# Transformer block with MLA and forget-gate attention, gated merge, output projection

A Trainium2 kernel in Tile, and a series of changes to it. Each change is traced through the code, then its result is given.

The kernel normalises and transposes the tokens, then runs 16 attention stages, alternating forget-gate (`br` 1) and MLA (`br` 0) head pairs, and finally merges the gated branches and projects them. Weights arrive by DMA as raw tiles through `wload`. They are split into high and low parts (F32R, or F16 after a power-of-two scale per weight tile in `Halved`) and multiplied in three TensorE passes that accumulate in PSUM. ScalarE writes the high parts and the exponentials, GpSimd or VectorE the low parts, VectorE the row peaks and reciprocals. PE follows code order under `manual_schedule`; Tile supplies all semaphores and gives each tag its slots. Each stage interleaves its own scores with a `fill` list that computes the next stage's projections, and `sets` names the weights prepared ahead.

## The inputs

The reference program's inputs, by name, type and shape:

~~~text
x: float32 [1, 512, 1024]
meta_tokens: float32 [16, 1024]
pre_norm_g: float32 [1, 1024]
w_in: float32 [1, 1024, 7600]
fox_forget_b: float32 [1, 16]
mla_q_norm_g: float32 [1, 256]
mla_kv_norm_g: float32 [1, 128]
w_uq: float32 [1, 256, 1536]
w_ukv: float32 [1, 128, 2048]
w_br_mla: float32 [1, 1024, 1024]
w_br_fox: float32 [1, 1024, 1024]
w_out: float32 [1, 1024, 1024]
post_norm_g: float32 [1, 1024]
~~~

## The kernel

This version passes the check below. Parts that the changes do not touch are left out, as marked.

~~~python
import math
from contextlib import ExitStack, nullcontext
import numpy as np
import concourse.bass as bass
import concourse.tile as tile
from concourse import mybir
from concourse.masks import make_identity
from concourse._compat import with_exitstack
F32 = mybir.dt.float32
F32R = mybir.dt.float32r
F16 = mybir.dt.float16
BF16 = mybir.dt.bfloat16
I32 = mybir.dt.int32
AF = mybir.ActivationFunctionType
ALU = mybir.AluOpType
AX = mybir.AxisListType
PSUM = bass.MemoryType.PSUM
DRAM = bass.MemoryType.DRAM
D = 1024
S = 512
META = 16
L = S + META
NH = 16
KD = D // 128
EPS = 1e-6
R_Q = 256
R_KV = 128
NOPE = 64
ROPE = 32
HD = 64
THETA = 10000.0
O_CQ, O_ZM, O_FQ, O_FK, O_FV, O_F, O_ZF, O_GA, O_GB = 0, 416, 1440, 2464, 3488, 4512, 4528, 5552, 6576
NSM = R_Q + R_KV + ROPE + NH
SC_MLA = 1.0 / math.sqrt(NOPE + ROPE)
SC_FOX = 4.0 / math.sqrt(HD)
NEG = -1.0e30
PSCALE = 512.0
GRP = ((0, 1, 2), (3,))
SF_STEP = 272
PN_STEP = 5
HALF = 272
CUT = 240
ROW = 64
ROW16 = 32
def f32(ap):
    return ap.bitcast(F32)
@with_exitstack
def block_kernel(ctx: ExitStack, tc: tile.TileContext, x, meta_tokens, pre_norm_g, w_in, fox_forget_b,
# ... lines 49 to 58 left out
    const = ctx.enter_context(tc.tile_pool(name="const", bufs=1))
    dram = ctx.enter_context(tc.tile_pool(name="dram", bufs=1, space=DRAM))
    ident = const.tile([128, 128], F32, tag="ident", name="ident")
    make_identity(nc, ident)
    eps_t = const.tile([128, 32], F32, tag="eps", name="eps_t")
    nc.gpsimd.memset(eps_t[:, 0:1], EPS)
    nc.gpsimd.memset(eps_t[:, 1:2], 4.0 * EPS)
    uTh, uTl = [const.tile([128, KD, L], F32R, tag=f"token{n}", name=n) for n in ("uTh", "uTl")]
    hTh, hTl = (const.tile([128, KD, ROW16 + L - META], F16, tag=f"token{n}", name=n)[:, :, ROW16 - META :] for n in ("hTh", "hTl"))
    spread = const.tile([128, 128], BF16, tag="spread", name="spread")
    nc.gpsimd.memset(spread, 2.0 ** -14)
    su = const.tile([128, 16], F32, tag="su", name="su")
    padp = ctx.enter_context(tc.tile_pool(name="padp", bufs=1, side="right"))
    pad = padp.tile([128, 40], F32, tag="pad", name="pad")
    c_dram = dram.tile([NH, L], F32, tag="cdram", name="c_dram")
    qpe_dram = dram.tile([NH, 2, 2, 16, S], F32, tag="qpedram", name="qpe_dram")
    wp = ctx.enter_context(tc.tile_pool(name="wp", bufs=3))
    UP = 16
    uid = [0]
    written, sums_out = [False], []
    behind, lead, exps, held, first, halved, lowered = [], [], [], [], [], {}, {}
    def dma(out, src, start=None):
        with tc.issue_after(sums_out[0]) if written[0] and sums_out else nullcontext():
            ins = (start or nc.sync.dma_start)(out=out, in_=src)
        if written[0]:
            tc.keep_in_program_order(ins)
        return ins.ins
    def mm(*a, **k):
        nc.tensor.matmul(*a, **k)
    def tps(*a):
        nc.tensor.transpose(*a)
    def split_lo(eng, lo, src, hi):
        return eng.tensor_tensor(out=lo, in0=src, in1=f32(hi), op=ALU.subtract)
    loads, more = [0], [None]
    def wload(srcs, room=None):
        uid[0] += 1
        u = uid[0]
        loads[0] += 1
        if room is not None:
            raw = room()
        elif more[0] is not None and loads[0] % 5 > 2:
            raw = more[0].tile([128, 1024], F32, tag="wraw2", name=f"wraw{u}")
        else:
            raw = wp.tile([128, 1024], F32, tag="wraw", name=f"wraw{u}")
        n = 0
        parts = []
        for src in srcs:
            dims = src.shape[1:]
            w = int(np.prod(dims))
            names = "abcd"[: len(dims)]
            pat = f"p ({' '.join(names)}) -> p {' '.join(names)}"
            rv = raw[:, n : n + w].rearrange(pat, **{c: d for c, d in zip(names, dims)})
            dma(rv, src)
            parts.append((n, w))
            n += w
        return u, raw, parts, n
    low = [nc.gpsimd]
    def room_of(u, up=0):
        w = wp.tile([128, 2112], F32R, tag="w", name=f"w{u}")
        return [w[:, o + up : o + up + 1024] for o in (0, 1024)]
    def wsplit(ld, up=0):
        u, raw, parts, n = ld
        wh, wl = room_of(u, up)
        with tc.issue_after(behind[0]) if behind else nullcontext(), tc.high_priority(offset=first[0]) if first else nullcontext():
            nc.scalar.copy(wh[:, :n], raw[:, :n])
        with tc.issue_after(held[0]) if held else nullcontext():
            split_lo(low[0], wl[:, :n], raw[:, :n], wh[:, :n])
        return [(wh[:, o : o + w], wl[:, o : o + w]) for o, w in parts]
    def wunit(srcs):
        return wsplit(wload(srcs))
    def weights(srcs, wrap, up=0):
        st = {}
        def load():
            if "l" not in st:
                st["l"] = wload(srcs())
        def get():
            load()
            return wrap(wsplit(st["l"], up))
        get.load = load
        return get
    scp = ctx.enter_context(tc.tile_pool(name="scp", bufs=6))
    scale_bank = [None]
    def scales(ws):
        st = {}
        def peak(j):
            raw = ws[j].load()[1]
            if "sc" not in st:
                st["sc"] = scp.tile([128, 16], F32, tag="sc", name=f"sc{ws[0].src and uid[0]}")
            mp = st["sc"][:, 0:2].bitcast(BF16)[:, j : j + 1]
            tc.keep_in_program_order(nc.vector.tensor_reduce(out=mp, in_=raw, op=ALU.max, axis=AX.X, apply_absolute_value=True))
        def run_():
            if "done" in st:
                return
            st["done"] = True
            for w in ws:
                w.peak()
            sc, n = st["sc"], len(ws)
            ps = scale_bank[0](f"scale{uid[0]}")[:, 0:n]
            mm(ps, spread, sc[:, 0:2].bitcast(BF16)[:, 0:n], start=True, stop=True)
            t, inv, r = (sc[:, o : o + n] for o in (3, 7, 11))
            with tc.high_priority(offset=200):
                nc.vector.tensor_scalar(out=t.bitcast(I32), in0=ps.bitcast(I32), scalar1=0x7F800000, scalar2=0x00800000,
                                        op0=ALU.bitwise_and, op1=ALU.bitwise_or)
                nc.vector.reciprocal(inv, t)
                nc.gpsimd.tensor_scalar(out=r, in0=t, scalar1=su[:, 5:6], scalar2=1.0, op0=ALU.mult, op1=ALU.mult)
            for j, w in enumerate(ws):
                w.s, w.r = inv[:, j : j + 1], r[:, j : j + 1]
        for j, w in enumerate(ws):
            w.scale, w.at = run_, j
            w.lift = lambda j=j: peak(j)
    class Halved:
        def __init__(self, src, room=None):
            self.src, self.room, self.ld, self.seen, self.scale, self.made = src, room, None, False, None, None
        def load(self):
            if self.ld is None:
                self.ld = wload([self.src()], self.room)
            return self.ld
        def peak(self):
            if not self.seen:
                self.seen = True
                self.lift()
        def __call__(self):
            if self.made is not None:
                return self.made
            if self.scale is None:
                scales([self])
            self.scale()
            u, raw, parts, n = self.ld
            room = wp.tile([128, 2112], F32R, tag="w", name=f"w{u}")
            hi, lo = (room.bitcast(F16)[:, o : o + 1024] for o in (0, 1024))
            with tc.issue_after(behind[0]) if behind else nullcontext(), tc.high_priority(offset=first[0]) if first else nullcontext():
                nc.scalar.activation(hi, raw, AF.Copy, scale=self.s)
            with tc.issue_after(held[0]) if held else nullcontext():
                if low[0] is nc.vector:
                    nc.vector.scalar_tensor_tensor(out=lo, in0=raw, scalar=self.s, in1=hi, op0=ALU.mult, op1=ALU.subtract)
                else:
                    whole_ = f32(room[:, 1024:2048])
                    nc.gpsimd.tensor_scalar(out=whole_, in0=raw, scalar1=self.s, scalar2=1.0, op0=ALU.mult, op1=ALU.mult)
                    nc.gpsimd.tensor_tensor(out=lo, in0=whole_, in1=hi, op=ALU.subtract)
            self.made = by_k((hi, lo), KD)
            return self.made
    def by_k(part, nk):
        h, l = (t.rearrange("p (k f) -> p k f", k=nk) for t in part)
        return (lambda k: h[:, k, :]), (lambda k: l[:, k, :])
    def passes(ps, wh, wl, ah, al, nk, sl):
        n = 0
        for k in range(nk):
            for w, a in ((wh, ah), (wh, al), (wl, ah)):
                mm(ps, w(k), a(k)[:, sl], start=(n == 0), stop=(n == 3 * nk - 1))
                n += 1
    thp = ctx.enter_context(tc.tile_pool(name="thp", bufs=5, side="right"))
    cctx = ExitStack()
    cqk = cctx.enter_context(tc.tile_pool(name="cqk", bufs=1))
    cTh, cTl = (cqk.tile([128, 3, ROW + L - META], F32R, tag=n, name=n)[:, :, ROW - META :] for n in ("cTh", "cTl"))
    accp = ctx.enter_context(tc.tile_pool(name="accp", bufs=3, space=PSUM))
    def acc(name):
        return accp.tile([128, 512], F32, tag="acc", name=name)
    ths = {}
    def unit(name, getw, act, nk, sls, done, banks=None):
        st = {}
        out = []
        def prep():
            if "w" not in st:
                st["w"] = getw()
            return True
# ... lines 224 to 226 left out
                def fn(i=i, sl=sl, k=k, n=n):
                    if "b" not in st:
                        st["b"] = prep()
                        for load in getattr(out[0][1], "nxt", ()):
                            load()
                    if k == 0:
                        st["ps"] = (banks or acc)(f"{name}{i}")
                    ps = st["ps"][:, :n]
                    (wh, wl), (ah, al) = st["w"], act(k)
                    for q, (w, a) in enumerate(((wh, ah), (wh, al), (wl, ah))):
                        mm(ps, w(k), a[:, sl], start=(k == 0 and q == 0), stop=(k == nk - 1 and q == 2))
                    if k == nk - 1:
                        done(i, ps)
# ... lines 240 to 247 left out
    REAL = [slice(META, L)]
    ALLT = [slice(0, HALF), slice(HALF, L)]
    def u_act(k):
        return hTh[:, k, :], hTl[:, k, :]
    def cq_act(k):
        return cTh[:, k, :], cTl[:, k, :]
    def ckv_act(k):
        return cTh[:, 2, :], cTl[:, 2, :]
    def win_w(off, i, room=None):
        return Halved(lambda: win[:, :, off + 128 * i : off + 128 * i + 128], room)
    def run(steps):
        for _, fn in steps:
            fn()
    fctx = ExitStack()
    hlp = fctx.enter_context(tc.tile_pool(name="hlp", bufs=2))
    fx = fctx.enter_context(tc.tile_pool(name="fx", bufs=1))
    KP = [fx.tile([128, L], F32R, tag=n, name=n) for n in ("KPH", "KPL")]
    nc.vector.memset(f32(KP[1]), 0.0)
    hls = {}
    def hl_done(key, n, w, getw=None):
        def done(i, ps):
            if i == 0:
                hls[key] = hlp.tile([128, 2, n], F32R, tag=f"hl{key[0]}", name="hl" + "".join(map(str, key)))
# ... lines 271 to 280 left out
    def q_fox(pr):
        w = win_w(O_FQ, pr)
        return unit(f"fq{pr}", w, u_act, KD, REAL, hl_done(("q", 1, pr), S, S, w))
    def k_fox(pr):
        w = win_w(O_FK, pr)
        return unit(f"fk{pr}", w, u_act, KD, ALLT, hl_done(("k", 1, pr), L, HALF, w), keybank[0])
    lctx = ExitStack()
    with ExitStack() as ph:
        pa = ph.enter_context(tc.tile_pool(name="pa", bufs=2))
        pa1 = ph.enter_context(tc.tile_pool(name="pa1", bufs=1))
        pal = lctx.enter_context(tc.tile_pool(name="pal", bufs=1, side="right"))
        ppt = ph.enter_context(tc.tile_pool(name="ppt", bufs=2, space=PSUM))
        pps = ph.enter_context(tc.tile_pool(name="pps", bufs=2, space=PSUM, side="right"))
        warm = pa1.tile([1, 16], F32, tag="warm", name="warm")
# ... lines 295 to 297 left out
        def load_h(t):
            pool, tag = (wp, "wraw") if t < 3 else (pa, "ht")
            hts[t] = pool.tile([128, D], F32, tag=tag, name=f"ht{t}")
# ... lines 301 to 308 left out
        g8 = pa1.tile([KD, 128], F32, tag="g8", name="g8")
        nc.sync.dma_start(g8, pre_norm_g[0].rearrange("(k p) -> k p", p=128))
        gcol = pa1.tile([128, KD], F32, tag="gcol", name="gcol")
        load_h(1)
        wsh = pa1.tile([128, KD, NSM], F32R, tag="wsh", name="wsh")
        wsl = pa1.tile([128, KD, NSM], F32R, tag="wsl", name="wsl")
        wsr = []
        nsm0 = NSM - NH
        for c in range(4):
            r = pa.tile([128, 2, NSM], F32, tag="wsr", name=f"wsr{c}", bufs=4)
# ... lines 319 to 321 left out
        def small_hi(c, copy):
            return copy(wsh[:, 2 * c : 2 * c + 2, :], wsr[c])
        def small_lo(c, eng):
            cs = slice(2 * c, 2 * c + 2)
            return eng.tensor_tensor(out=wsl[:, cs, :], in0=wsr[c], in1=f32(wsh[:, cs, :]), op=ALU.subtract)
        for t in (2, 4, 3):
            load_h(t)
        gq = pa1.tile([128, R_Q + R_KV], F32, tag="gq", name="gq")
        nc.sync.dma_start(gq[:, 0:R_Q], mla_q_norm_g[0:1].broadcast_to([128, R_Q]))
        nc.sync.dma_start(gq[:, R_Q:], mla_kv_norm_g[0:1].broadcast_to([128, R_KV]))
        rt = pa1.tile([128, 5, 4, 16], F32, tag="rt", name="rt")
        nc.sync.dma_start(rt, rope_tok)
        fb = pa1.tile([NH, 1], F32, tag="fb", name="fb")
        nc.sync.dma_start(fb, fox_forget_b.rearrange("a h -> h a"))
        fa = pal.tile([NH, 3, L], F32, tag="fa", name="fa")
        nc.gpsimd.memset(fa[:, 2], 0.0)
        fT = thp.tile([128, L], F32, tag="th", name="fT")[0:NH]
        def rstd(dst, ss, n, epsc, rows, pin=lambda ins: ins):
            pin(nc.scalar.activation(dst, ss, AF.Sqrt, bias=eps_t[:rows, epsc : epsc + 1], scale=1.0 / n))
            pin(nc.vector.reciprocal(dst, dst))
        nc.vector.tensor_reduce(out=su[0:KD, 8:9].bitcast(BF16)[:, 0:1], in_=g8, op=ALU.max, axis=AX.X, apply_absolute_value=True)
        hns, sts, pts0, squared = {}, {}, {}, {}
        def squares(t, pin):
            rows = 128 if t < 4 else META
            ht = hts[t]
            hn = hns[t] = pa.tile([128, D], F32, tag="hn", name=f"hn{t}", bufs=3)
            st1 = sts[t] = pa.tile([128, 16], F32, tag="st1", name=f"st1_{t}")
# ... lines 349 to 363 left out
        def turn(t, which=range(2)):
            rows = 128 if t < 4 else META
            for half in which:
                pt = acc(f"pt{t}_{half}").rearrange("p (a b) -> p a b", a=4) if t in (1, 4) else \
                    ppt.tile([128, 4, 128], F32, tag="pt", name=f"pt{t}_{half}")
                pts0[t, half] = pt
                for kk in range(4):
                    k = 4 * half + kk
                    tps(pt[:, kk, :rows], hns[t][:rows, 128 * k : 128 * k + 128], ident[:rows, :rows])
        def turned(t, lo, ks, pin):
            rows, d0 = (128, META + 128 * t) if t < 4 else (META, 0)
            for k in ks:
# ... lines 376 to 382 left out
        def turned_all(t):
            rows, d0 = (128, META + 128 * t) if t < 4 else (META, 0)
            for half in range(2):
                um = pa.tile([128, 4, 16], F32, tag="um", name=f"um{t}_{half}")
# ... lines 387 to 392 left out
                nc.gpsimd.tensor_tensor(out=hTl[:, ks, ts], in0=um, in1=hTh[:, ks, ts], op=ALU.subtract)
        def widened(t, half, lo):
            ks, ts = slice(4 * half, 4 * half + 4), slice(META + 128 * t, META + 128 * t + 128)
            if lo:
# ... lines 397 to 399 left out
        def narrowed(t):
            ts = slice(META + 128 * t, META + 128 * t + 128)
            rest = pa.tile([128, D], F32, tag="hn", name=f"rest{t}", bufs=3).rearrange("p (k s) -> p k s", k=KD)
# ... lines 403 to 406 left out
        def small(t, which, ks=range(KD)):
            d0, q0 = (META + 128 * t, 0) if t < 4 else (0, R_Q)
            if t not in psms:
                psms[t] = acc("psm4") if t == 4 else pps.tile([128, 512], F32, tag="psm", name=f"psm{t}")
# ... lines 411 to 417 left out
        def back(t):
            rows, d0, q0 = (128, META + 128 * t, 0) if t < 4 else (META, 0, R_Q)
            psm = psms[t]
            sm = pa.tile([128, NSM], F32, tag="sm", name=f"sm{t}")
            st2 = pa.tile([128, 16], F32, tag="st2", name=f"st2_{t}")
# ... lines 423 to 427 left out
            tm = [pa.tile([128, 2, 16], F32, tag="tm", name=f"tm{t}"), psm[:, NSM : NSM + 32].rearrange("p (c f) -> p c f", c=2)]
# ... lines 429 to 440 left out
        def latent(t, sm):
            rows, d0, q0 = (128, META + 128 * t, 0) if t < 4 else (META, 0, R_Q)
            k0 = R_Q + R_KV
            pc = pps.tile([128, 4, 128], F32, tag="pc", name=f"pc{t}", bufs=1)
# ... lines 445 to 462 left out
        gps = ppt.tile([128, 4, 128], F32, tag="pt", name="gps")
# ... lines 464 to 535 left out
        scale_bank[0] = lambda name: ppt.tile([128, 4, 128], F32, tag="pt", name=name)[:, 0]
# ... lines 537 to 574 left out
    PAIRED = [i + 4 * j for i in range(4) for j in range(2)]
    gates = [(i, br) for br in (1, 0) for i in PAIRED]
    thx = [None]
    def gate_unit(room=None, w=None):
        i, br = gates.pop(0)
        w = w or win_w((O_GA, O_GB)[br], i, room)
        def done(_, ps):
            if len(ths) % 7 > 4:
                ths[i, br] = thx[0].tile([128, S], F32, tag="thx", name=f"th{i}{br}")
            else:
                ths[i, br] = thp.tile([128, L], F32, tag="th", name=f"th{i}{br}")[:, 0:S]
            nc.scalar.activation(ths[i, br], ps, AF.Tanh, scale=w.r)
        return unit(f"pg{i}{br}", w, u_act, KD, REAL, done)
    with ExitStack() as att:
        att.enter_context(tc.manual_schedule(engines={mybir.EngineType.PE}))
        ac = att.enter_context(tc.tile_pool(name="ac", bufs=1))
        aw = att.enter_context(tc.tile_pool(name="aw", bufs=2))
        more[0] = att.enter_context(tc.tile_pool(name="wx", bufs=2))
        stp = att.enter_context(tc.tile_pool(name="stp", bufs=1, space=PSUM))
        ovp = att.enter_context(tc.tile_pool(name="ovp", bufs=1, space=PSUM))
        def bank(tag):
            return lambda name: stp.tile([128, 512], F32, tag=tag, name=name)
        def ov_bank(name):
            return ovp.tile([128, 512], F32, tag="ov", name=name)
        def two(tag):
            return lambda name: bank(tag + name[-1])(name)
        keybank[0] = lambda name: bank("b0")(name) if name[-1] == "0" else acc(name)
        cb = [[thp.tile([128, L], F32, tag="th", name=f"cb{n}{h}") for h in range(2)] for n in "pm"]
        QP = ac.tile([128, S], F32R, tag="QP", name="QP")
        maskt = ac.tile([128, L + 16], BF16, tag="maskt", name="maskt")
        nc.gpsimd.memset(maskt, 0.0)
        nc.gpsimd.affine_select(out=maskt[:, 400:L], in_=maskt[:, 400:L], pattern=[[-1, 128]], base=0,
                                channel_multiplier=1, compare_op=ALU.is_ge, fill=NEG)
        pn = [ac.tile([128, n, 2, 128], F16, tag=f"pn{g}", name=f"pn{g}") for g, n in enumerate((17, 9))]
        ptt = ac.tile([128, 18, 512], F16, tag="pt", name="pt")
        pts = [ptt.rearrange("p (t h) c -> p h t c", h=2)[:, h] for h in range(2)]
        vh = ac.tile([128, 9, 128], F16, tag="vh", name="vh")
        vps = [ac.tile([128, 9, 128], F16, tag=f"vp{s}", name=f"vp{s}") for s in range(2)]
# ... lines 613 to 618 left out
        def load_qp(pr):
            dma(f32(QP), qpe_dram[2 * pr : 2 * pr + 2].rearrange("h i x f s -> (h i x f) s"))
        def q_mla(pr):
            ld = []
            def load():
                if not ld:
                    ld.append(wload([wuq[:, :, 192 * pr : 192 * pr + 192], wukv[:, 256 * pr : 256 * pr + 256]]))
            def get():
                load()
                u, raw, _, _ = ld[0]
                wh, wl = room_of(u)
                cuts = [(raw[:, 0:384].rearrange("p (b e) -> p b e", e=96)[:, :, 0:NOPE], lambda t: t[:, 0:256].rearrange("p (b e) -> p b e", e=NOPE)),
                        (raw[:, 384:640].rearrange("p (h a e) -> p a h e", h=2, a=2), lambda t: t[:, 256:512].rearrange("p (a h e) -> p a h e", a=2, h=2))]
                for src, to in cuts:
                    with tc.issue_after(behind[0]) if behind else nullcontext():
                        nc.scalar.copy(to(wh), src)
                for src, to in cuts:
                    split_lo(nc.gpsimd, to(wl), src, to(wh))
                w = mw[pr] = [(wh[:, o : o + 128], wl[:, o : o + 128]) for o in range(0, 512, 128)]
                return (lambda k: w[k][0]), (lambda k: w[k][1])
            get.load = load
            halves = hl_done(("q", 0, pr), S, S)
            def q_done(i, ps):
                halves(i, ps)
                if pr:
                    load_qp(pr)
            return unit(f"mq{pr}", get, cq_act, 2, REAL, q_done)
        def pe_unit(g):
            def room():
                if g == 0:
                    return [ptt[:, 8 * n : 8 * n + 8].rearrange("p a b -> p (a b)").bitcast(F32).rearrange("p (c s) -> p c s", c=4)
                            for n in range(2)]
                return gT[0][:, 4:8], gT[1][:, 4:8]
            def results(x):
                if g == 0:
                    return gT[x][:, 4:6]
                return room()[x][:, 2:4]
            if g == 0:
                nc.sync.dma_start(room()[0][:, 0:2], rope_pe)
            out = []
            w = {}
            def half(xi, ws=None):
                if ws:
                    w[0] = ws
                return (lambda k: w[0][2 * xi + k][0]), (lambda k: w[0][2 * xi + k][1])
            def srcs():
                if g:
                    tc.keep_in_program_order(nc.sync.dma_start(room()[0][:, 0:2], rope_pe))
                return [wuqh[:, k, 8 * g : 8 * g + 8, NOPE + 16 * x : NOPE + 16 * x + 16]
                        for x in range(2) for k in range(2)]
            for xi in range(2):
                get = (lambda: half(1)) if xi else weights(srcs, lambda ws: half(0, ws))
                def done(i, ps, xi=xi):
                    r0, tt = room()
                    for cs in range(2):
                        nc.vector.tensor_tensor(out=tt[:, 2 * xi + cs], in0=ps, in1=r0[:, cs], op=ALU.mult)
                out += unit(f"ppe{g}{xi}", get, cq_act, 2, REAL, done)
            def rest(x):
                tt, rr = room()[1], results(x)
                with nullcontext() if g else tc.issue_after(masks[0]):
                    nc.gpsimd.tensor_tensor(out=tt[:, x], in0=tt[:, x], in1=tt[:, 3 - x], op=(ALU.subtract, ALU.add)[x])
                hi, lo = rr[:, 0], rr[:, 1]
                nc.gpsimd.tensor_copy(hi.bitcast(F32R), tt[:, x])
                split_lo(nc.gpsimd, lo.bitcast(F32R), tt[:, x], hi)
                if g:
                    store(x, 0, 8)
                else:
                    for h in range(2):
                        for i in range(2):
                            r = 64 * h + 32 * i + 16 * x
                            dma(f32(QP[r : r + 16]), rr[16 * h : 16 * h + 16, i])
            def store(x, a, b):
                for i in range(2):
                    dma(qpe_dram[8 * g + a : 8 * g + b, i, x], results(x)[16 * a : 16 * b, i])
            return out, rest, store
        mw = {}
        def k_mla(pr):
            return unit(f"mk{pr}", lambda: by_k(mw[pr][2], 1), ckv_act, 1, ALLT, hl_done(("k", 0, pr), L, HALF), two("b"))
        vsc = {}
        def v_unit(br, pr):
# ... lines 699 to 704 left out
            def done(i, ps):
                if i == 0:
                    st["sc"] = aw.tile([128, 16], F32, tag="vsc", name=f"vsc{br}{pr}", bufs=4)
# ... lines 708 to 735 left out
            def tr():
                dma(vps[br], vh.rearrange("p t c -> p (t c)"), nc.sync.dma_start_transpose)
            return unit(f"v{br}{pr}", get, act, nk, ALLT, done, two("c")), [(0, tr)]
        sils = {}
        def z_unit(br, pr):
            w = win_w((O_ZM, O_ZF)[br], pr)
            def done(i, pz):
                sil = aw.tile([128, S], F32, tag="sil", name=f"sil{br}{pr}")
# ... lines 744 to 753 left out
        def attention(br, pr):
# ... lines 755 to 757 left out
            q, k = hls["q", br, pr], hls["k", br, pr]
            def sets(h, b, c0, w):
                hs = slice(64 * h, 64 * h + 64)
                qs, ks = slice(128 * b, 128 * b + 128), slice(c0, c0 + w)
# ... lines 762 to 767 left out
            def sf_of(h, b):
                o, n = SF_STEP * (b % 3), 144 + 128 * b
                return sfs[b // 3][:, h, o : o + n]
# ... lines 771 to 788 left out
            def scores():
                for t in ("nb", "su", "ri"):
                    sums[t] = aw.tile([128, 2, 4], F32, tag=t, name=f"{t}{nm_}")
                for g in range(2):
                    sfs[g] = aw.tile([128, 2, (2 * SF_STEP + 400, L)[g]], F32, tag=f"sf{g}", name=f"sf{nm_}{g}", bufs=1)
                for rooms, parts in (([acc, acc], ((1, 0, 272, 0), (3, 0, CUT, 272))),
                                     ([bank("b0"), bank("b1")], ((0, 0, 144, 0), (3, CUT, L - CUT, 144))),
                                     ([bank("c0"), bank("c1")], ((2, 0, 400, 0),))):
                    ps = [room(f"st{nm_}{parts[0][0]}{h}") for h, room in enumerate(rooms)]
                    own = []
                    for b, c0, w, o in parts:
                        own.append((b, c0, w, o, ps))
                        for i, ops in enumerate(zip(*(sets(h, b, c0, w) for h in range(2)))):
                            for h, (Q, K) in enumerate(ops):
                                mm(ps[h][:, o : o + w], Q, K, start=(i == 0), stop=(i == last_set))
# ... lines 804 to 810 left out
            def exponentials(bs):
                with tc.high_priority(offset=60):
                    for b in bs:
                        for h in range(2):
                            sf = sf_of(h, b)
                            exps[b // 3] = nc.scalar.activation(sf, sf, AF.Exp, bias=sums["nb"][:, h, b : b + 1],
                                                                scale=-1.0, accum_out=sums["su"][:, h, b : b + 1]).ins
            def inverse(su, ri):
                nc.vector.tensor_scalar(out=su, in0=su, scalar1=1.0 / PSCALE, scalar2=None, op0=ALU.mult)
                return nc.vector.reciprocal(ri, su).ins
            def norm(g):
                def fn():
                    b0, nb_ = GRP[g][0], len(GRP[g])
                    su, ri = (sums[t][:, :, b0 : b0 + nb_] for t in ("su", "ri"))
                    if not (three_first and g):
                        inv = inverse(su, ri)
                    if three_first and g == 0:
                        with tc.issue_after(inv):
                            evict([p_ for p_ in places if p_[0] == 3])
                    mt = aw.tile([128, 2, nb_, META], F32, tag=f"mt{g}", name=f"mt{nm_}{g}", bufs=1)
                    src = sfs[g][:, :, 0 : SF_STEP * nb_].rearrange("p h (b c) -> p h b c", b=nb_)[:, :, :, 0:META]
                    dst = pn[g][:, 0 : PN_STEP * nb_].rearrange("p (b t) h c -> p h b t c", b=nb_)[:, :, :, 0]
                    nc.gpsimd.tensor_tensor(out=mt, in0=src, in1=ri.unsqueeze(3).broadcast_to([128, 2, nb_, META]),
                                            op=ALU.mult)
                    hi, lo, hi2 = (dst[:, :, :, 32 * i : 32 * i + META] for i in range(3))
                    nc.gpsimd.tensor_copy(hi, mt)
                    lead[:] = [nc.gpsimd.tensor_tensor(out=lo, in0=mt, in1=hi, op=ALU.subtract).ins]
                    nc.gpsimd.tensor_copy(hi2, mt)
                    def parts(b, h):
                        sf = sf_of(h, b)[:, META:].rearrange("p (j c) -> p j c", c=128)
                        t0 = PN_STEP * (b % 3) + 1
                        hi, lo = (pn[g][:, t0 : t0 + 2 * b + 2, h].rearrange("p (j l) c -> p j l c", l=2)[:, :, i]
                                  for i in range(2))
                        return sf, hi, lo, sums["ri"][:, h, b : b + 1]
                    def high(b, h):
                        sf, hi, _, rib = parts(b, h)
                        normed[:] = [nc.scalar.activation(hi, sf, AF.Copy, scale=rib).ins]
                    def lower(b, h):
                        sf, hi, lo, rib = parts(b, h)
                        nc.vector.scalar_tensor_tensor(out=lo, in0=sf, scalar=rib, in1=hi, op0=ALU.mult, op1=ALU.subtract)
                    early = three_first and g == 0
                    for b in GRP[g]:
                        if early and b == GRP[g][-1]:
                            for h in range(2):
                                high(b, h)
                            with tc.issue_after(normed[0]):
                                exponentials((3,))
                            inv = inverse(*(sums[t][:, :, 3:4] for t in ("su", "ri")))
                            with tc.issue_after(inv):
                                for h in range(2):
                                    lower(b, h)
                            continue
                        for h in range(2):
                            high(b, h)
                            lower(b, h)
                    for b in GRP[g]:
                        t0, n = PN_STEP * (b % 3), 2 * b + 3
                        dma(ptt[:, 0 : 2 * n, 128 * b : 128 * b + 128], pn[g][:, t0 : t0 + n].rearrange("p t h c -> p (t h c)"),
                            nc.sync.dma_start_transpose)
                return fn
# ... lines 871 to 883 left out
        def stores(a, b):
            written[0] = True
            for x in range(2):
                store0(x, a, b)
            written[0] = False
        def bias(pr):
            return [nc.sync.dma_start(cb[0][h], c_dram[2 * pr + h : 2 * pr + h + 1].broadcast_to([128, L])).ins
                    for h in range(2)][1:]
        def masked_bias():
            for h in range(2):
                plain, masked = cb[0][h], cb[1][h]
                with tc.issue_after(lead[0]) if lead else nullcontext():
                    nc.gpsimd.tensor_copy(masked[:, 0:META], plain[:, 0:META])
                    masks[:] = [nc.gpsimd.affine_select(out=masked[:, META:].rearrange("p (b c) -> p b c", c=128),
                                            in_=plain[:, META:].rearrange("p (b c) -> p b c", c=128),
                                            pattern=[[0, 4], [-1, 128]], base=0, channel_multiplier=1,
                                            compare_op=ALU.is_ge, fill=NEG).ins]
        def in_order():
            written[0] = True
# ... lines 903 to 909 left out
        def ahead(steps):
            fns = [fn for _, fn in steps if hasattr(fn, "load")]
            for n, fn in enumerate(fns):
                fn.nxt = [f.load for f in fns[n + 1 : n + 4] if not hasattr(f, "halved")]
# ... lines 914 to 917 left out
        opening = pe0 + v + [(0, in_order)] + g[:4]
        begun = g[4:]
        zs = {pr: (z_unit(1, pr), z_unit(0, pr)) for pr in range(NH // 2)}
        feeds = {n: feed(*stages[n]) for n in range(1, len(stages))}
        last_gates = [gate_unit() for _ in range(3)]
        tail = gate_unit()
        after = [gate_unit() for _ in range(2)]
        def halves_of(units):
            ws = [u[0][1].halved for u in units]
            scales(ws)
            return ws
        sets = [halves_of(((tail, *after) if n + 1 == len(stages) else zs[pr + 1]) if not br else feeds[n + 2] if n + 2 < len(stages) else last_gates)
                for n, (br, pr) in enumerate(stages)]
        first_z = halves_of(zs[0])
        def call(*fns):
            return [(0, fn) for fn in fns]
        def loads_of(ws):
            return call(*[w.load for w in ws])
        fills, middles = [], []
        for si, (br, pr) in enumerate(stages):
            last = si + 1 == len(stages)
            ws = sets[si]
            if br == 1:
                za, zb = zs[pr]
                q, k, v = feeds[si + 1]
                fill = (vts[br, pr] if pr else begun) + za + q + zb[:3] + k + zb[3:5] + v + call(ws[0].scale, ws[0]) + zb[5:] + call(ws[1])
                fill += loads_of(sets[si + 1])
                middles.append([])
            else:
                q, k, v = last_gates if last else feeds[si + 1]
                if last:
                    fill = vts[br, pr] + q + k[:4] + call(ws[0].scale, ws[0]) + k[4:] + v + call(ws[1])
                else:
                    fill = vts[br, pr] + q + k[:KD] + v[:4] + call(ws[0].scale, ws[0]) + v[4:] + k[KD:] + call(ws[1]) + loads_of(sets[si + 1])
                middles.append([sets[si - 1][2]])
            if si == 5:
                pe, rest1, _ = pe_unit(1)
                fill[20:20] = pe
            fills.append(fill)
        ahead(opening + sum(fills, []) + tail)
        for w in first_z:
            w.load()
        run(pe0)
        sums_out[:] = bias(0)
        behind.clear()
# ... lines 963 to 967 left out
        gT += [const.tile([128, KD, S], F32, tag=f"tokenuT{n}", name=f"gT{i}") for i, n in enumerate("hl")]
        for w in first_z:
            w.peak()
        run(opening[len(pe0) : -4])
        first_z[0].scale()
        first_z[0]()
        for w in sets[0]:
            w.load()
        behind[:] = [halved[("k", 1, 0), 1]]
        run(opening[-4:])
        behind.clear()
        late = []
        for si, (br, pr) in enumerate(stages):
            last = si + 1 == len(stages)
            sc, n0, n1, va = attention(br, pr)
            fill = fills[si]
            sc()
            for fn in late:
                fn()
            if si == 0:
                run(fill[:5])
                run(vts[1, 0] + pe_rest)
                n0()
                bias(1)
                low[0] = nc.vector
                for ahead_ in [fn.prep for _, fn in fill[5:] if hasattr(fn, "prep")][:2]:
                    first[:] = [60]
                    with tc.issue_after(whole[0]):
                        ahead_()
                    first.clear()
                low[0] = nc.gpsimd
                n1()
                for w in sets[0]:
                    w.peak()
                run(fill[5:])
            else:
                if si == 1:
                    stores(2, 4)
                run(fill[:3])
                if si == 3:
                    stores(4, 8)
                run(fill[3:5])
                if si == 1:
                    behind[:] = exps[:1]
                if si == 2:
                    behind.clear()
                n0()
                if pr and not (br or last):
                    bias(pr + 1)
                for job in middles[si]:
                    job()
                run(fill[5:9])
                run(fill[9:11])
                if br:
                    behind[:] = [halved[("k", 1, pr), 1]]
                run(fill[11:12])
                if br:
                    behind.clear()
                n1()
                for w in sets[si]:
                    w.peak()
                if not (br or last):
                    masked_bias()
                if 6 <= si < 8:
                    written[0] = True
                    rest1(si - 6)
                    written[0] = False
                run(fill[12:])
            written[0] = False
            if si == 1:
                behind[:] = [halved[("k", 1, 1), 0]]
            late = [va]
        run(tail[:4])
        after[1][0][1].halved()
        va()
        run(tail[4:])
    more[0] = None
    fctx.close()
    cctx.close()
    low[0] = nc.vector
    with ExitStack() as mg:
        mg.enter_context(tc.manual_schedule(engines={mybir.EngineType.PE}))
        m1 = mg.enter_context(tc.tile_pool(name="m1", bufs=1, side="right"))
        mgg = ExitStack()
        m2 = mgg.enter_context(tc.tile_pool(name="m2", bufs=1))
        HK = KD // 2
        gh, gl = (m2.tile([128, KD, S], F32R, tag=n, name=n) for n in ("gh", "gl"))
        thx[0] = mgg.enter_context(tc.tile_pool(name="thx", bufs=2))
        sp = mgg.enter_context(tc.tile_pool(name="sp", bufs=5, space=PSUM))
        tb = [m1.tile([128, HK, 512], F32, tag=f"tb{n}", name=f"tb{n}") for n in range(4)]
        a1 = [m1.tile([128, HK, 256], F32R, tag=n, name=n) for n in ("a1h", "a1l")]
        a2 = [m1.tile([128, HK, S], F32R, tag=n, name=n) for n in ("a2h", "a2l")]
        mx = gT[0]
        sh, sl = [], []
        def spare_room(n, dt):
            return m1.tile([128, 1024], dt, tag=f"room{n}", name=f"room{n}_{uid[0]}")
        def sum_rooms():
            for n in "hl":
                t = const.tile([128, 2, 1024], F32R, tag=f"tokenhT{n}", name=f"sums{n}")
# ... lines 1067 to 1073 left out
            def get():
                return by_k(wunit([wbr[br][:, :, 128 * i : 128 * i + 128]])[0], KD)
            def done(_, ps):
                nc.vector.scalar_tensor_tensor(out=gT[br][:, i], in0=ths[i, br], scalar=1.0, in1=ps, op0=ALU.add, op1=ALU.mult)
# ... lines 1078 to 1100 left out
        def split_to(to, src):
            nc.scalar.copy(to[0], src)
            split_lo(nc.vector, to[1], src, to[0])
        A11, A12, A22, S1 = ([t[:, kb[q], ts] for t in (gh, gl)] for q, ts in ((0, lo_), (1, lo_), (1, up), (0, up)))
        S2, S3, S4 = a1, [t[:, :, lo_] for t in a2], [t[:, :, up] for t in a2]
        g11, g21, g12, g22 = (gT[1][:, kb[q], ts] for q, ts in ((0, lo_), (0, up), (1, lo_), (1, up)))
        def comb(out, p, q, op=ALU.subtract):
            nc.vector.tensor_tensor(out=out, in0=p, in1=q, op=op)
        def pair_py(i, br):
# ... lines 1110 to 1113 left out
            X, Y, Z = (sp.tile([128, 512], F32, tag="s", name=f"{n}{i}{br}")[:, 0:256] for n in "xyz")
# ... lines 1115 to 1117 left out
            def take(src):
# ... lines 1119 to 1124 left out
                return to
            def prod(ps, a, w, first, last):
                q = 0
                for k in range(HK):
# ... lines 1129 to 1185 left out
        def bank_s(name):
            return sp.tile([128, 512], F32, tag="s", name=name)
# ... lines 1188 to 1225 left out
        o1 = mg.enter_context(tc.tile_pool(name="o1", bufs=1))
        op5 = mg.enter_context(tc.tile_pool(name="op5", bufs=5, space=PSUM))
        yo, xr = (o1.tile([128, 4, D], F32, tag=n, name=n) for n in ("yo", "xr"))
        gp = o1.tile([128, D], F32, tag="gp", name="gp")
        ss = pad[:, 16:32].rearrange("p (t n) -> p t n", t=4)
        jk = op5.tile([128, 512], F32, tag="po", name="jk")
# ... lines 1232 to 1235 left out
        def plain(kb, n, c):
            k0 = HK * kb + 2 * c
            return by_k(wunit([wout[:, k0 : k0 + 2, 512 * n : 512 * n + 512]])[0], 2)
# ... lines 1239 to 1248 left out
        pin = tc.keep_in_program_order
        def block(ps, a, t0, w, c, r, first, last, cs=slice(0, 512)):
            q = 0
            for kk in range(2):
                k = 2 * c + kk
                ts = slice(t0 + 128 * r, t0 + 128 * r + 128)
                for x, b in ((a[0], w[0]), (a[1], w[0]), (a[0], w[1])):
                    mm(ps[r][:, cs], x[:, k, ts], b(kk)[:, cs], start=(first and c == 0 and q == 0), stop=(last and c == 1 and q == 5),
                       skip_group_check=True)
                    q += 1
        def product(ps, a, t0, getw, first, last):
            for c in range(2):
                w = getw(c)
                for r in range(2):
                    block(ps, a, t0, w, c, r, first, last)
        def squares_of(src, t, n, w=512):
            nc.scalar.activation(jk[:, :w], src, AF.Square, accum_out=ss[:, t, n : n + 1])
        def first_sum(t, n):
            pin(nc.vector.tensor_scalar(out=ss[:, t, 2:3], in0=ss[:, t, n : n + 1], scalar1=1.0 / D, scalar2=4.0 * EPS,
                                        op0=ALU.mult, op1=ALU.add))
        def scaled_g(t, sl, src=None):
            pin(nc.vector.tensor_tensor(out=yo[:, t, sl], in0=yo[:, t, sl] if src is None else src, in1=gp[:, sl], op=ALU.mult))
        def finish_t(t, n, order):
# ... lines 1272 to 1277 left out
        X, Z = ([op5.tile([128, 512], F32, tag="po", name=f"{n}{r}") for r in range(2)] for n in "xz")
        Y = [acc(f"y{r}") for r in range(2)]
# ... lines 1280 to 1322 left out
_INS = ['x', 'meta_tokens', 'pre_norm_g', 'w_in', 'fox_forget_b', 'mla_q_norm_g', 'mla_kv_norm_g', 'w_uq', 'w_ukv',
        'w_br_mla', 'w_br_fox', 'w_out', 'post_norm_g']
_OUTS = [((1, S, D), 'float32')]
def _rope_tables():
# ... lines 1327 to 1335 left out
    pe = np.stack([np.tile(cos[META:].T, (8, 1)), np.tile(sin[META:].T, (8, 1))], axis=1)
    return {'rope_tok': tok, 'rope_pe': np.ascontiguousarray(pe)}
def kernel(**inputs):
# ... lines 1339 to 1345 left out
    for name in _INS + ['rope_tok', 'rope_pe']:
        a = np.ascontiguousarray(inputs[name] if name in inputs else tables[name])
        arrays[f"in_{name}_dram"] = a
        args.append(nc.dram_tensor(f"in_{name}_dram", a.shape, _mybir.dt.from_np(a.dtype), kind="ExternalInput").ap())
    for i, (shape, dtype) in enumerate(_OUTS):
        dt = _mybir.dt.from_np(np.dtype(dtype))
        args.append(nc.dram_tensor(f"out_{i}_dram", shape, dt, kind="ExternalOutput").ap())
# ... lines 1353 to 1357 left out
~~~

## The check

Each version is built for the chip and then run in the instruction-level simulator with its race detector on. The run must end, and the outputs must be finite and agree with the reference within bounds. A version can fail by a data race (a PSUM bank conflict among them), a semaphore race, a deadlock, NaN or inf, wrong values, a read of memory that it has not written, or a refusal by the build. The simulator fills memory that was never written with NaN and refuses most reads of bytes that still belong to an earlier tile. Tile gives a tile its slot at its first write; tiles of one tag take their slots in the order in which the code first writes them, while other ready work may be reordered; a deadlock over slots is found when the kernel is built.

## Change 1, to the kernel above

~~~diff
--- before.py
+++ after.py
@@ -40,7 +40,7 @@
 PN_STEP = 5
 HALF = 272
 CUT = 240
-ROW = 64
+ROW = 16
 ROW16 = 32
 def f32(ap):
     return ap.bitcast(F32)
@@ -96,8 +96,10 @@
         loads[0] += 1
         if room is not None:
             raw = room()
-        elif more[0] is not None and loads[0] % 5 > 2:
+        elif more[0] is not None and loads[0] % 8 > 4:
             raw = more[0].tile([128, 1024], F32, tag="wraw2", name=f"wraw{u}")
+        elif cycle[0] and loads[0] % cycle[0] < 2:
+            raw = f32(wp.tile([128, 1088], F32R, tag="wb", name=f"wraw{u}", bufs=2)[:, 0:1024])
         else:
             raw = wp.tile([128, 1024], F32, tag="wraw", name=f"wraw{u}")
         n = 0
@@ -112,13 +114,20 @@
             parts.append((n, w))
             n += w
         return u, raw, parts, n
-    low = [nc.gpsimd]
+    low, rooms, cycle = [nc.gpsimd], [0], [5]
     def room_of(u, up=0):
-        w = wp.tile([128, 2112], F32R, tag="w", name=f"w{u}")
-        return [w[:, o + up : o + up + 1024] for o in (0, 1024)]
+        rooms[0] += 1
+        tag, n = ("wb", 2) if rooms[0] % 3 == 0 else ("w", 4)
+        return [wp.tile([128, 1088], F32R, tag=tag, name=f"{a}{u}", bufs=n)[:, up : up + 1024] for a in ("w", "wl")]
+    def half_rooms(u):
+        w = wp.tile([128, 1088], F32R, tag="w", name=f"w{u}", bufs=4)
+        return w[:, 0:512], w[:, 512:1024]
     def wsplit(ld, up=0):
         u, raw, parts, n = ld
-        wh, wl = room_of(u, up)
+        if n > 512:
+            wh, wl = room_of(u, up)
+        else:
+            wh, wl = half_rooms(u)
         with tc.issue_after(behind[0]) if behind else nullcontext(), tc.high_priority(offset=first[0]) if first else nullcontext():
             nc.scalar.copy(wh[:, :n], raw[:, :n])
         with tc.issue_after(held[0]) if held else nullcontext():
@@ -184,7 +193,7 @@
                 scales([self])
             self.scale()
             u, raw, parts, n = self.ld
-            room = wp.tile([128, 2112], F32R, tag="w", name=f"w{u}")
+            room = wp.tile([128, 1088], F32R, tag="w", name=f"w{u}", bufs=4)
             hi, lo = (room.bitcast(F16)[:, o : o + 1024] for o in (0, 1024))
             with tc.issue_after(behind[0]) if behind else nullcontext(), tc.high_priority(offset=first[0]) if first else nullcontext():
                 nc.scalar.activation(hi, raw, AF.Copy, scale=self.s)
@@ -192,9 +201,8 @@
                 if low[0] is nc.vector:
                     nc.vector.scalar_tensor_tensor(out=lo, in0=raw, scalar=self.s, in1=hi, op0=ALU.mult, op1=ALU.subtract)
                 else:
-                    whole_ = f32(room[:, 1024:2048])
-                    nc.gpsimd.tensor_scalar(out=whole_, in0=raw, scalar1=self.s, scalar2=1.0, op0=ALU.mult, op1=ALU.mult)
-                    nc.gpsimd.tensor_tensor(out=lo, in0=whole_, in1=hi, op=ALU.subtract)
+                    nc.gpsimd.tensor_scalar(out=raw, in0=raw, scalar1=self.s, scalar2=1.0, op0=ALU.mult, op1=ALU.mult)
+                    nc.gpsimd.tensor_tensor(out=lo, in0=raw, in1=hi, op=ALU.subtract)
             self.made = by_k((hi, lo), KD)
             return self.made
     def by_k(part, nk):
@@ -589,7 +597,8 @@
         att.enter_context(tc.manual_schedule(engines={mybir.EngineType.PE}))
         ac = att.enter_context(tc.tile_pool(name="ac", bufs=1))
         aw = att.enter_context(tc.tile_pool(name="aw", bufs=2))
-        more[0] = att.enter_context(tc.tile_pool(name="wx", bufs=2))
+        cycle[0] = 8
+        more[0] = att.enter_context(tc.tile_pool(name="wx", bufs=3))
         stp = att.enter_context(tc.tile_pool(name="stp", bufs=1, space=PSUM))
         ovp = att.enter_context(tc.tile_pool(name="ovp", bufs=1, space=PSUM))
         def bank(tag):
@@ -816,7 +825,7 @@
                             exps[b // 3] = nc.scalar.activation(sf, sf, AF.Exp, bias=sums["nb"][:, h, b : b + 1],
                                                                 scale=-1.0, accum_out=sums["su"][:, h, b : b + 1]).ins
             def inverse(su, ri):
-                nc.vector.tensor_scalar(out=su, in0=su, scalar1=1.0 / PSCALE, scalar2=None, op0=ALU.mult)
+                nc.vector.scalar_tensor_tensor(out=su, in0=su, scalar=1.0 / PSCALE, in1=su, op0=ALU.mult, op1=ALU.min)
                 return nc.vector.reciprocal(ri, su).ins
             def norm(g):
                 def fn():
@@ -940,16 +949,17 @@
             if br == 1:
                 za, zb = zs[pr]
                 q, k, v = feeds[si + 1]
-                fill = (vts[br, pr] if pr else begun) + za + q + zb[:3] + k + zb[3:5] + v + call(ws[0].scale, ws[0]) + zb[5:] + call(ws[1])
-                fill += loads_of(sets[si + 1])
+                fill = (vts[br, pr] if pr else begun) + za + q + zb[:3] + k + zb[3:5] + v + call(ws[0]) + zb[5:] + call(ws[1])
                 middles.append([])
             else:
                 q, k, v = last_gates if last else feeds[si + 1]
                 if last:
-                    fill = vts[br, pr] + q + k[:4] + call(ws[0].scale, ws[0]) + k[4:] + v + call(ws[1])
+                    fill = vts[br, pr] + q + k[:4] + call(ws[0]) + k[4:] + v + call(ws[1])
                 else:
-                    fill = vts[br, pr] + q + k[:KD] + v[:4] + call(ws[0].scale, ws[0]) + v[4:] + k[KD:] + call(ws[1]) + loads_of(sets[si + 1])
+                    fill = vts[br, pr] + q + k[:KD] + v[:4] + call(ws[0]) + v[4:] + k[KD:] + call(ws[1])
                 middles.append([sets[si - 1][2]])
+            if si + 2 < len(stages):
+                fill += loads_of(sets[si + 2])
             if si == 5:
                 pe, rest1, _ = pe_unit(1)
                 fill[20:20] = pe
@@ -999,7 +1009,13 @@
                 n1()
                 for w in sets[0]:
                     w.peak()
-                run(fill[5:])
+                run(fill[5:9])
+                for w in sets[1]:
+                    w.load()
+                run(fill[9:-5])
+                for w in sets[1]:
+                    w.peak()
+                run(fill[-5:])
             else:
                 if si == 1:
                     stores(2, 4)
@@ -1014,6 +1030,7 @@
                 n0()
                 if pr and not (br or last):
                     bias(pr + 1)
+                sets[si][0].scale()
                 for job in middles[si]:
                     job()
                 run(fill[5:9])
@@ -1024,7 +1041,7 @@
                 if br:
                     behind.clear()
                 n1()
-                for w in sets[si]:
+                for w in sets[si + 1] if not last else ():
                     w.peak()
                 if not (br or last):
                     masked_bias()
~~~

It splits the `w` slots into `w` and `wb` tiles, lets some raw loads use `wb`, scales `raw` in place, and loads and peaks weight sets earlier. Two things are to be checked: whether `room_of` can always get both `wb` slots without waiting on a raw tile its own split reads, and whether raws loaded for `sets[si + 2]` leave slots for every load needed sooner.

`loads[0] % cycle[0] < 2` with `cycle[0] = 8` sends remainders 0 and 1 to the two `wb` slots. Seven early loads are of neither `sets` nor `q_mla`: stage 0's fox query, key and values, `pe_unit(0)`, gate `g`, two of `first_z`. Through `sets[5]` they become 7 + 3 + 1 + 2 + 3 + 2 + 1 + 3 + 2 = 24. So `sets[5][1]` and the third `q_mla` raw fill `wb`. Before the merge only `q_mla` calls `room_of` (`pe_unit` splits just 512 columns), so this third call has `rooms[0] % 3 == 0`: `wh` and `wl` are `wb` too.

`nc.scalar.copy(to(wh), src)` waits for a slot. Its own raw is freed only after `split_lo`, which needs `wh` and `wl`: three tiles, two slots. The other raw is freed by stage 5's `call(ws[1])`, behind that stage's `spread` matmul, which PE order puts behind this unit's matmuls. The circle is closed.

This unit's three tiles would close it even without the raw of `sets[5][1]`. A second risk, `cycle[0]` staying 8 in the merge, comes after attention and is never reached.

Verdict: it deadlocks.

Result: the version deadlocked.

~~~text
DeadlockException: Deadlock detected!
Tile w25_2283 (needed by I-2285, InstTensorCopy from kernel.py::643) is waiting for a slot of tag 'wb' of pool 'wp' (bufs=2); all of that tag's slots are held by wraw24_2128, wraw25_2224.
Tile wraw31_2742 (needed by I-2743, InstDMACopy from kernel.py::82) is waiting for a slot of tag 'wraw2' of pool 'wx' (bufs=3); all of that tag's slots are held by wraw23_2126, wraw29_2502, wraw30_2740.
Tile wraw34_3008 (needed by I-3009, InstDMACopy from kernel.py::82) is waiting for a slot of tag 'wraw' of pool 'wp' (bufs=3); all of that tag's slots are held by wraw26_2387, wraw27_2389, wraw28_2391.
Tile w29_2630 (needed by I-2631, InstTensorCopy from kernel.py::132) is waiting for a slot of tag 'w' of pool 'wp' (bufs=4); all of that tag's slots are held by w18_2122, w20_2366, w21_2383, w22_2549.
[cut]
~~~

## Change 2, to the kernel above

~~~diff
--- before.py
+++ after.py
@@ -40,7 +40,7 @@
 PN_STEP = 5
 HALF = 272
 CUT = 240
-ROW = 64
+ROW = 16
 ROW16 = 32
 def f32(ap):
     return ap.bitcast(F32)
@@ -96,8 +96,10 @@
         loads[0] += 1
         if room is not None:
             raw = room()
-        elif more[0] is not None and loads[0] % 5 > 2:
+        elif more[0] is not None and loads[0] % 8 > 4:
             raw = more[0].tile([128, 1024], F32, tag="wraw2", name=f"wraw{u}")
+        elif cycle[0] and loads[0] % cycle[0] < 2:
+            raw = f32(wp.tile([128, 1088], F32R, tag="wb", name=f"wraw{u}", bufs=2)[:, 0:1024])
         else:
             raw = wp.tile([128, 1024], F32, tag="wraw", name=f"wraw{u}")
         n = 0
@@ -112,13 +114,20 @@
             parts.append((n, w))
             n += w
         return u, raw, parts, n
-    low = [nc.gpsimd]
+    low, rooms, cycle = [nc.gpsimd], [0], [5]
     def room_of(u, up=0):
-        w = wp.tile([128, 2112], F32R, tag="w", name=f"w{u}")
-        return [w[:, o + up : o + up + 1024] for o in (0, 1024)]
+        rooms[0] += 1
+        tag, n = ("wb", 2) if rooms[0] % 3 == 0 else ("w", 4)
+        return [wp.tile([128, 1088], F32R, tag=tag, name=f"{a}{u}", bufs=n)[:, up : up + 1024] for a in ("w", "wl")]
+    def half_rooms(u):
+        w = wp.tile([128, 1088], F32R, tag="w", name=f"w{u}", bufs=4)
+        return w[:, 0:512], w[:, 512:1024]
     def wsplit(ld, up=0):
         u, raw, parts, n = ld
-        wh, wl = room_of(u, up)
+        if n > 512:
+            wh, wl = room_of(u, up)
+        else:
+            wh, wl = half_rooms(u)
         with tc.issue_after(behind[0]) if behind else nullcontext(), tc.high_priority(offset=first[0]) if first else nullcontext():
             nc.scalar.copy(wh[:, :n], raw[:, :n])
         with tc.issue_after(held[0]) if held else nullcontext():
@@ -184,7 +193,7 @@
                 scales([self])
             self.scale()
             u, raw, parts, n = self.ld
-            room = wp.tile([128, 2112], F32R, tag="w", name=f"w{u}")
+            room = wp.tile([128, 1088], F32R, tag="w", name=f"w{u}", bufs=4)
             hi, lo = (room.bitcast(F16)[:, o : o + 1024] for o in (0, 1024))
             with tc.issue_after(behind[0]) if behind else nullcontext(), tc.high_priority(offset=first[0]) if first else nullcontext():
                 nc.scalar.activation(hi, raw, AF.Copy, scale=self.s)
@@ -192,9 +201,8 @@
                 if low[0] is nc.vector:
                     nc.vector.scalar_tensor_tensor(out=lo, in0=raw, scalar=self.s, in1=hi, op0=ALU.mult, op1=ALU.subtract)
                 else:
-                    whole_ = f32(room[:, 1024:2048])
-                    nc.gpsimd.tensor_scalar(out=whole_, in0=raw, scalar1=self.s, scalar2=1.0, op0=ALU.mult, op1=ALU.mult)
-                    nc.gpsimd.tensor_tensor(out=lo, in0=whole_, in1=hi, op=ALU.subtract)
+                    nc.gpsimd.tensor_scalar(out=raw, in0=raw, scalar1=self.s, scalar2=1.0, op0=ALU.mult, op1=ALU.mult)
+                    nc.gpsimd.tensor_tensor(out=lo, in0=raw, in1=hi, op=ALU.subtract)
             self.made = by_k((hi, lo), KD)
             return self.made
     def by_k(part, nk):
@@ -589,7 +597,8 @@
         att.enter_context(tc.manual_schedule(engines={mybir.EngineType.PE}))
         ac = att.enter_context(tc.tile_pool(name="ac", bufs=1))
         aw = att.enter_context(tc.tile_pool(name="aw", bufs=2))
-        more[0] = att.enter_context(tc.tile_pool(name="wx", bufs=2))
+        cycle[0] = 8
+        more[0] = att.enter_context(tc.tile_pool(name="wx", bufs=3))
         stp = att.enter_context(tc.tile_pool(name="stp", bufs=1, space=PSUM))
         ovp = att.enter_context(tc.tile_pool(name="ovp", bufs=1, space=PSUM))
         def bank(tag):
@@ -626,7 +635,7 @@
             def get():
                 load()
                 u, raw, _, _ = ld[0]
-                wh, wl = room_of(u)
+                wh, wl = half_rooms(u)
                 cuts = [(raw[:, 0:384].rearrange("p (b e) -> p b e", e=96)[:, :, 0:NOPE], lambda t: t[:, 0:256].rearrange("p (b e) -> p b e", e=NOPE)),
                         (raw[:, 384:640].rearrange("p (h a e) -> p a h e", h=2, a=2), lambda t: t[:, 256:512].rearrange("p (a h e) -> p a h e", a=2, h=2))]
                 for src, to in cuts:
@@ -816,7 +825,7 @@
                             exps[b // 3] = nc.scalar.activation(sf, sf, AF.Exp, bias=sums["nb"][:, h, b : b + 1],
                                                                 scale=-1.0, accum_out=sums["su"][:, h, b : b + 1]).ins
             def inverse(su, ri):
-                nc.vector.tensor_scalar(out=su, in0=su, scalar1=1.0 / PSCALE, scalar2=None, op0=ALU.mult)
+                nc.vector.scalar_tensor_tensor(out=su, in0=su, scalar=1.0 / PSCALE, in1=su, op0=ALU.mult, op1=ALU.min)
                 return nc.vector.reciprocal(ri, su).ins
             def norm(g):
                 def fn():
@@ -940,8 +949,7 @@
             if br == 1:
                 za, zb = zs[pr]
                 q, k, v = feeds[si + 1]
-                fill = (vts[br, pr] if pr else begun) + za + q + zb[:3] + k + zb[3:5] + v + call(ws[0].scale, ws[0]) + zb[5:] + call(ws[1])
-                fill += loads_of(sets[si + 1])
+                fill = (vts[br, pr] if pr else begun) + za + q + zb[:3] + k + zb[3:5] + v + call(ws[0]) + zb[5:] + call(ws[1])
                 middles.append([])
             else:
                 q, k, v = last_gates if last else feeds[si + 1]
@@ -999,7 +1007,13 @@
                 n1()
                 for w in sets[0]:
                     w.peak()
-                run(fill[5:])
+                run(fill[5:9])
+                for w in sets[1]:
+                    w.load()
+                run(fill[9:-5])
+                for w in sets[1]:
+                    w.peak()
+                run(fill[-5:])
             else:
                 if si == 1:
                     stores(2, 4)
@@ -1014,6 +1028,7 @@
                 n0()
                 if pr and not (br or last):
                     bias(pr + 1)
+                sets[si][0].scale()
                 for job in middles[si]:
                     job()
                 run(fill[5:9])
@@ -1024,7 +1039,7 @@
                 if br:
                     behind.clear()
                 n1()
-                for w in sets[si]:
+                for w in sets[si + 1] if not last else ():
                     w.peak()
                 if not (br or last):
                     masked_bias()
@@ -1041,7 +1056,7 @@
         after[1][0][1].halved()
         va()
         run(tail[4:])
-    more[0] = None
+    more[0], cycle[0] = None, 0
     fctx.close()
     cctx.close()
     low[0] = nc.vector
~~~

It splits the `w` slots into `w` and `wb` tiles, puts some raw loads in `wb` until attention ends, gives `q_mla` `half_rooms`, and peaks sets one stage earlier. Two things are to be checked: whether raws in `wb` free their slots without waiting on a `room_of` pair that needs them, and whether a load first started by `peak` gets its slot without work ordered after its `tensor_reduce`.

`q_mla` takes `half_rooms`, one tile of tag `w`; its cuts fill columns 0 to 511 of each half. `pe_unit` splits 4 x 128 = 512 columns, which is not `n > 512`, and `Halved` takes one `w` tile. In attention `wb` therefore holds raws only, each read into a `w` tile; every split takes one such tile, as before, from four slots instead of three. The last of the attention raws is read by `after[1][0][1].halved()`, and then `cycle[0] = 0` shuts the `wb` branch, so no raw there waits on a `room_of` pair.

Remainders 5 to 7 use three `wraw2` slots, 0 and 1 two `wb`, 2 to 4 three `wraw`: eight loads, eight slots. When `peak` loads `sets[si + 1]`, the raws still unsplit in code order are `sets[si]`, `sets[si + 1]` and, in stage 5, the `pe_unit` load, fewer than 3 + 3 + 1 = 7 and all among the newest seven. `middles` has called `sets[si - 1][2]` before `n1()`. The load eight back was split by earlier code, so its slot depends on nothing behind the pinned `tensor_reduce`.

Verdict: it passes the check.

Result: the version passed the check.

## Change 3, on top of change 2

~~~diff
--- before.py
+++ after.py
@@ -96,10 +96,8 @@
         loads[0] += 1
         if room is not None:
             raw = room()
-        elif more[0] is not None and loads[0] % 8 > 4:
+        elif more[0] is not None and loads[0] % 8 > 2:
             raw = more[0].tile([128, 1024], F32, tag="wraw2", name=f"wraw{u}")
-        elif cycle[0] and loads[0] % cycle[0] < 2:
-            raw = f32(wp.tile([128, 1088], F32R, tag="wb", name=f"wraw{u}", bufs=2)[:, 0:1024])
         else:
             raw = wp.tile([128, 1024], F32, tag="wraw", name=f"wraw{u}")
         n = 0
@@ -954,10 +952,12 @@
             else:
                 q, k, v = last_gates if last else feeds[si + 1]
                 if last:
-                    fill = vts[br, pr] + q + k[:4] + call(ws[0].scale, ws[0]) + k[4:] + v + call(ws[1])
+                    fill = vts[br, pr] + q + k[:4] + call(ws[0]) + k[4:] + v + call(ws[1])
                 else:
-                    fill = vts[br, pr] + q + k[:KD] + v[:4] + call(ws[0].scale, ws[0]) + v[4:] + k[KD:] + call(ws[1]) + loads_of(sets[si + 1])
+                    fill = vts[br, pr] + q + k[:KD] + v[:4] + call(ws[0]) + v[4:] + k[KD:] + call(ws[1])
                 middles.append([sets[si - 1][2]])
+            if si + 2 < len(stages):
+                fill += loads_of(sets[si + 2])
             if si == 5:
                 pe, rest1, _ = pe_unit(1)
                 fill[20:20] = pe
~~~

It takes raw loads out of `wb`, sends five of every eight attention loads to `wraw2`, and ends each stage's fill, the last two apart, by loading `sets[si + 2]`. Two things are to be checked: whether three `wraw2` slots serve five consecutive loads without waiting on a raw whose last reader comes later, and whether every set's `scale` runs before its first use without the removed calls.

`loads[0] % 8 > 2` sends remainders 3 to 7 to three `wraw2` slots. Seven early loads are of neither `sets` nor `q_mla`: stage 0's fox query, key and values, `pe_unit(0)`, gate `g`, two of `first_z`. `sets[0]` through `sets[4]` and two `q_mla` loads add 3 + 2 + 3 + 2 + 3 + 2 = 15. After these 22, `sets[5]` gets remainders 7 and 0, the third `q_mla` 1, `sets[6]` 2, 3 and 4, and `pe_unit(1)` 5. So `sets[5][0]`, `sets[6][1]` and `sets[6][2]` hold `wraw2` when the `pe_unit(1)` DMA needs a slot.

`sets[6]` is read in stages 6 and 7. `sets[5][0]` is read by stage 5's `call(ws[0])`, after 1 + 8 + 8 + 4 = 21 steps, and `fill[20:20] = pe` comes earlier. Both splits write tag `w`, in code order: the call's tile waits for the `pe` tile, that copy waits for its raw, and the raw waits for the slot which the call frees. The circle is closed.

Scales are not at fault: `sets[si][0].scale()` follows `n0()`, and `__call__` itself runs `self.scale()`.

Verdict: it deadlocks.

Result: the version deadlocked.

~~~text
DeadlockException: Deadlock detected!
Tile wraw33_3002 (needed by I-3003, InstDMACopy from kernel.py::82) is waiting for a slot of tag 'wraw' of pool 'wp' (bufs=3); all of that tag's slots are held by wraw24_2126, wraw26_2384, wraw32_2835.
Tile wraw29_2499 (needed by I-2500, InstDMACopy from kernel.py::82) is waiting for a slot of tag 'wraw2' of pool 'wx' (bufs=3); all of that tag's slots are held by wraw23_2124, wraw27_2386, wraw28_2388.
If the tiles on a line above must be live at the same time, raise bufs= for their tag or give some of them another tag.
  line 1368, in kernel: with _tile.TileContext(nc) as tc:
~~~
